# A change to a kernel

A Trainium2 kernel in raw Bass. Each change is traced through the code before it is run; then its result is given, and at the end why.

## The inputs

From the reference program:

~~~python
D_MODEL = 1024
BATCH = 1
SEQ = 512
DEPTH = 2
DEC_BATCH = 8
DEC_SEQ = 16
PAST_LEN = 1024
CHUNK = 64
N_META = 16
Q_BLOCK = 128
EPS = 1e-6
MLA_HEADS = 8
QK_NOPE = 64
QK_ROPE = 32
V_HEAD = 64
Q_LORA = 256
KV_LORA = 128
ROPE_THETA = 10000.0
HG_HEADS = 4
HG_DK = 128
HG_DV = 128
D_FF = 2816
CONV_W = 3
MLA_WIDTH = MLA_HEADS * V_HEAD
HG_KW = HG_HEADS * HG_DK
HG_WIDTH = HG_HEADS * HG_DV
MIX_WIDTH = MLA_WIDTH + HG_WIDTH
IN_WIDTH = Q_LORA + KV_LORA + QK_ROPE + 2 * HG_KW + 2 * HG_WIDTH
kernel_name = 'hymba_mla_hgrn2_convglu_stream_step'
_drawn_inputs = setup_inputs
def setup_inputs(seed: int = 0) -> dict:
    key = jax.random.key(seed)
    ks = jax.random.split(key, 26)
    f32 = jnp.float32
    def nrm(k, shape, scale=1.0):
        return jax.random.normal(k, shape, f32) * scale
    def gain(k, shape):
        return 1.0 + 0.05 * jax.random.normal(k, shape, f32)
    return {
        'x_prompt': nrm(ks[0], (BATCH, SEQ, D_MODEL)),
        'x_sample': nrm(ks[1], (DEC_BATCH, DEC_SEQ, D_MODEL)),
        'cache_kv_latent': nrm(ks[2], (DEPTH, DEC_BATCH, PAST_LEN, KV_LORA)),
        'cache_k_rope': nrm(ks[3], (DEPTH, DEC_BATCH, PAST_LEN, QK_ROPE)),
        'state_hgrn': nrm(ks[4], (DEPTH, DEC_BATCH, HG_HEADS, HG_DK, HG_DV), 0.5),
        'state_ffn_conv': nrm(ks[5], (DEPTH, DEC_BATCH, CONV_W - 1, D_FF)),
        'meta_tokens': nrm(ks[6], (N_META, D_MODEL)),
        'w_in': nrm(ks[7], (DEPTH, D_MODEL, IN_WIDTH), D_MODEL ** -0.5),
        'norm_mix_pre': gain(ks[8], (DEPTH, D_MODEL)),
        'norm_mix_post': gain(ks[9], (DEPTH, D_MODEL)),
        'q_norm': gain(ks[10], (DEPTH, Q_LORA)),
        'kv_norm': gain(ks[11], (DEPTH, KV_LORA)),
        'w_uq': nrm(ks[12], (DEPTH, Q_LORA, MLA_HEADS * (QK_NOPE + QK_ROPE)), Q_LORA ** -0.5),
        'w_uk': nrm(ks[13], (DEPTH, KV_LORA, MLA_HEADS, QK_NOPE), KV_LORA ** -0.5),
        'w_uv': nrm(ks[14], (DEPTH, KV_LORA, MLA_HEADS, V_HEAD), KV_LORA ** -0.5),
        'hg_lower_bounds': 1.0 + 0.1 * jax.random.normal(ks[15], (DEPTH, HG_KW), f32),
        'hg_out_norm': gain(ks[16], (DEPTH, HG_DV)),
        'w_out': nrm(ks[17], (DEPTH, MIX_WIDTH, D_MODEL), MIX_WIDTH ** -0.5),
        'norm_ffn_pre': gain(ks[18], (DEPTH, D_MODEL)),
        'norm_ffn_post': gain(ks[19], (DEPTH, D_MODEL)),
        'w_ffn_up': nrm(ks[20], (DEPTH, D_MODEL, 2 * D_FF), D_MODEL ** -0.5),
        'ffn_conv_w': nrm(ks[21], (DEPTH, CONV_W, D_FF), CONV_W ** -0.5),
        'ffn_conv_b': nrm(ks[22], (DEPTH, D_FF), 0.01),
        'w_ffn_down': nrm(ks[23], (DEPTH, D_FF, D_MODEL), D_FF ** -0.5),
        'final_norm': gain(ks[24], (D_MODEL,)),
    }
def setup_inputs(seed=0):
    import zlib
    import numpy as np
    out = dict(_drawn_inputs(seed))
    spreads = {}
    factors = {'q_norm': 4.356, 'ffn_conv_b': 6.862}
    for name, (base, spread) in spreads.items():
        noise = np.random.default_rng([zlib.crc32(name.encode()), seed]).standard_normal(out[name].shape)
        drawn = base * np.exp(spread * noise) if base else spread * noise
        out[name] = __import__('jax').numpy.asarray(drawn.astype(out[name].dtype))
    for name, factor in factors.items():
        out[name] = (out[name] * factor).astype(out[name].dtype)
    return out
~~~

## The kernel

This version passes the check below. Parts that the changes do not touch are left out, as marked.

~~~python
from contextlib import ExitStack
import numpy as np
import concourse.bass as bass
from concourse import mybir
F32 = mybir.dt.float32
F32R = mybir.dt.float32r
U8 = mybir.dt.uint8
BF16 = mybir.dt.bfloat16
ALU = mybir.AluOpType
ACT = mybir.ActivationFunctionType
AX_X = mybir.AxisListType.X
P = 128
D = 1024
KD = D // P
DEPTH = 2
META = 16
SEQ = 512
DB, DT = 8, 16
SAMP = DB * DT
PT = META + SEQ
T = PT + SAMP
HALF = T // 2
# ... lines 23 to 25 left out
HM, NOPE, ROPE, VH = 8, 64, 32, 64
QL, KL = 256, 128
HG = 4
FF = 2816
KF = FF // P
FH = KF // 2
# ... lines 32 to 35 left out
LEVELS = [64, 32, 16, 8, 4, 2, 1, 0]
MASK_AT = [0, 64, 128, 192, 520, 848, 1176, 1504, 1648]
W_PIECE = 1024
N_IN, N_UQ, N_OUT, N_UP, N_DOWN = 20, 2, KD, 2 * FH, FH
PIECES = N_IN + N_UQ + N_OUT + 2 * (N_UP + N_DOWN)
P_UQ = N_IN
P_OUT = P_UQ + N_UQ
P_UP = [P_OUT + N_OUT, P_OUT + N_OUT + N_UP + N_DOWN]
P_DOWN = [p + N_UP for p in P_UP]
RAW, SPL = 2, 3
# ... lines 46 to 49 left out
T_UK = T_UQ + HM
T_OUT = T_UK + HM // 2
T_UP = [T_OUT + KD, T_OUT + KD + 2 * FH + KD]
T_DOWN = [t + 2 * FH for t in T_UP]
TILES = T_DOWN[1] + KD
C_MIXPRE, C_MIXPOST, C_FFNPRE, C_FFNPOST = 0, 8, 16, 24
C_QN, C_KVN, C_HGN, C_LB0, C_LB1, C_FIN, C_CB, C_CW = 32, 34, 35, 36, 40, 44, 52, 74
NCOL = C_CW + 3 * KF
def build(nc, a):
# ... lines 59 to 62 left out
    with ctx:
        def S(name):
            if name not in sems:
                sems[name] = ctx.enter_context(nc.semaphore(name))
            return sems[name]
        X = sb(ctx, "X", [P, KD, T])
        Y = sb(ctx, "Y", [P, KD, T])
        Hh = sb(ctx, "Hh", [P, KD, T], F32R)
        Hl = sb(ctx, "Hl", [P, KD, T], F32R)
        wraw = sb(ctx, "wraw", [P, RAW, W_PIECE])
        whi = sb(ctx, "whi", [P, SPL, W_PIECE], F32R)
        wlo = sb(ctx, "wlo", [P, SPL, W_PIECE], F32R)
        ones = sb(ctx, "ones", [P, P])
# ... lines 76 to 79 left out
        cols = sb(ctx, "cols", [P, DEPTH, NCOL])
# ... lines 81 to 83 left out
        eps = sb(ctx, "eps", [P, 1])
# ... lines 85 to 87 left out
        acc = sb(ctx, "acc", [P, T])
        sq = sb(ctx, "sq", [P, 2, T])
        R = sb(ctx, "R", [P, T])
        R2 = sb(ctx, "R2", [P, T])
        tmp = sb(ctx, "tmp", [P, 2, T])
# ... lines 93 to 135 left out
        gh = sb(ff, "gh", [P, FH, T], F32R)
        gl = sb(ff, "gl", [P, FH, T], F32R)
# ... lines 138 to 140 left out
        cout = sb(ff, "cout", [P, KF, 2 + DB * 2])
        ff.close()
        def pb(name):
            return ctx.enter_context(nc.psum_tensor(name, [P, 1024], F32))
        G = [pb("G0"), pb("G1")]
        WA, WB = pb("WA"), pb("WB")
        def halves(ps, n=HALF, p0=0, p1=P):
            return ps[p0:p1, :].rearrange("p (a n) -> p a n", a=2)[:, :, 0:n]
        def two(ap, n=HALF):
# ... lines 150 to 156 stand in the diff
        def squares(n):
            l, i = divmod(n, N_NORM)
            return l * sum(NORM_SQ) + sum(NORM_SQ[:i])
        def by_pe(n):
            return n % N_NORM not in (N_MIXPOST, N_FFNPOST)
        adder = []
# ... lines 163 to 166 left out
        def sums(n):
            return sum(not by_pe(i) for i in range(n))
# ... lines 169 to 175 stand in the diff
            return p + 4 if p < T_LAT else p - T_LAT if p < N_IN else p
        def piece_end(g):
# ... lines 178 to 184 left out
            for hf in range(2):
                if P_UP[hf] <= p < P_DOWN[hf]:
                    return "tile", l * TILES + T_UP[hf] + p - P_UP[hf] + 1
                if P_DOWN[hf] <= p < P_DOWN[hf] + N_DOWN:
                    i = p - P_DOWN[hf]
# ... lines 190 to 198 stand in the diff
        def Pp(u):
            return R2[:, 0:PT] if u % 4 == 3 else Pp_[:, u % 4, :]
# ... lines 201 to 209 left out
        def hq(h): return Y[:, 4 * (h % 2) + 0, :]
        def hk(h): return Y[:, 4 * (h % 2) + 1, :]
# ... lines 212 to 223 stand in the diff
            def latents(l, b):
                sp.wait_ge(S("s_exp"), l * DB + b - 1)
                sp.dma_start(ckT[:, b % 2, :], a["ckT"][l, b]).then_inc(S(f"ck_in{b % 2}"), 16)
                sp.dma_start(cpe[64:96, b % 2, :], a["cpe"][l, b]).then_inc(S(f"ck_in{b % 2}"), 16)
            for g in range(DEPTH * PIECES):
# ... lines 229 to 236 left out
                if g >= RAW:
                    sp.wait_ge(S("w_split"), g - RAW + 1)
                sp.dma_start(wraw[:, g % RAW, :], a["wstream"][g // PIECES, stored(g % PIECES)])\
                    .then_inc(S(f"w_in{g % RAW}"), 16)
                if g == 0:
                    for k in range(1, KD, 2):
                        sp.dma_start(X[:, k, :], a["xT"][k]).then_inc(S(f"x_in{k}"), 16)
                if g == 1:
                    for t_, name in ((ones, "ones"), (ident, "ident"), (mask_f, "masks"), (reset_f, "reset"),
                                     (rope, "rope"), (ind_f, "ind")):
                        sp.dma_start(t_[:, :] if len(t_.shape) == 2 else t_[:, :, :], a[name]).then_inc(S("const"), 16)
        @block.gpsimd
# ... lines 249 to 258 stand in the diff
                pool.wait_ge(S("o"), n + 1)
                s3 = S0[:, h % 2, :].rearrange("p (b v) -> p b v", b=DB)
                pool.tensor_tensor(s3, s3, dec[:, :].rearrange("p (b a) -> p b a", a=1).broadcast_to([P, DB, P]),
                                   ALU.mult).then_inc(S("s0_decayed"), 1)
            def add_rotated(l, i):
                tt, h = l * TILES + T_UQ + i, Q_ORDER[i]
                pool.wait_ge(S(f"evac{tt % 2}"), slot_use(tt))
# ... lines 266 to 268 left out
            def split_out(l, heads):
                pool.wait_ge(S("tile"), l * TILES + T_UQ)
                for h in heads:
# ... lines 272 to 276 left out
                    pool.tensor_tensor(Hl[:, 4 + h, :], ob[:, h, :], Hh[:, 4 + h, :], ALU.subtract).then_inc(S("ob_split"), 1)
            def normalize(l):
                for u in range(1, NU):
# ... lines 280 to 282 left out
                    pool.tensor_tensor(pp, pp, mx[:, u % 4, 2:3].broadcast_to([P, n]), ALU.mult).then_inc(S("probs"), 1)
            for l in range(DEPTH):
# ... lines 285 to 292 left out
                for x in range(2):
                    if l or x:
                        pool.wait_ge(S("qpe"), 2 * l + x)
                    pool.tensor_copy((acc, R)[x][64:96, 0:512].rearrange("p (b h t) -> p h b t", h=HM, t=DT),
                                           Y[64:96, :, PT + 64 * x:PT + 64 * x + 64].rearrange("p h (b t) -> p h b t", t=DT))\
                        .then_inc(S("qpe"), 1)
# ... lines 299 to 306 stand in the diff
                return pe.matmul(out, lhsT, rhs, start=start, stop=stop, skip_group_check=True)
            def tr(out, in_):
                n = in_.shape[0]
                return pe.transpose(out, in_, ident[0:n, 0:n])
# ... lines 311 to 325 stand in the diff
                    m = mm(ps[:, 512 * x:512 * x + HALF], ones[:, :], sq[:, c % 2, HALF * x:HALF * x + HALF],
                           k == 0, k == NORM_SQ[n % N_NORM] - 1)
                m.then_inc(S("sq_summed"), 1)
            def tile_free(tt):
                if tt >= 2:
                    pe.wait_ge(S(f"evac{tt % 2}"), slot_use(tt) - 1)
            def tile(tt, chunks, rh, rl, ready=None, part=None, after=None):
                lo, hi = part or (0, len(chunks))
                if lo == 0:
                    tile_free(tt)
                for i in range(lo, hi):
                    g, c, k = chunks[i]
                    pe.wait_ge(S("w_split"), g + 1)
                    if ready is not None:
                        ready(k)
                    wh, wl = whi[:, g % SPL, c:c + P], wlo[:, g % SPL, c:c + P]
                    last = i == len(chunks) - 1
                    for x in range(2):
                        o = G[tt % 2][:, 512 * x:512 * x + HALF]
                        cs = slice(HALF * x, HALF * x + HALF)
                        mm(o, wl, rh[:, k, cs], i == 0, False)
                        mm(o, wh, rh[:, k, cs], False, False)
                        m = mm(o, wh, rl[:, k, cs], False, last)
                    if last:
                        m.then_inc(S("tile"), 1)
                    if c + P == W_PIECE and len(chunks) == FH and not last:
                        m.then_inc(S("w_mid"), 1)
                    if after is not None:
                        after(k)
# ... lines 355 to 360 stand in the diff
                if m:
# ... lines 362 to 369 left out
                bank = 512 * (lv % 2)
# ... lines 371 to 384 left out
                e.then_inc(S("A"), 1)
# ... lines 386 to 390 left out
            def turns(l, h):
                n = l * HG + h
                tv = l * TILES + T_HG + 4 * h
                pe.wait_ge(S(f"evac{tv % 2}"), slot_use(tv))
# ... lines 395 to 397 left out
                pe.wait_ge(S("rstd"), l * N_NORM + N_HG[h])
                to_tokens(WB, hk(h)).then_inc(S("k_turned"), 1)
            def state_sums(l, h):
# ... lines 401 to 409 left out
                mm(WA[:, 512:512 + P], ktok[0:META, 640:640 + P], vtok[0:META, 640:640 + P]).then_inc(S("dS"), 1)
# ... lines 411 to 428 left out
            def prompt_scores(l, u):
# ... lines 430 to 433 left out
                ps = (WA, G[0])[u % 2]
# ... lines 435 to 442 left out
            def prompt_turn(l, u):
                h, j = UNITS[u]
                ps, pp = (WB, G[1])[u % 2], Pp(u)
# ... lines 446 to 472 left out
            def sample_scores(l, b):
# ... lines 474 to 478 left out
                ps = (G[0], WA)[b % 2]
# ... lines 480 to 508 left out
            def sample_out(l, b):
# ... lines 510 to 515 left out
                for c in range(PC):
                    e = mm(o, ctok[:, b % 2, P * c:P * c + P], Pts[:, P * c:P * c + P], False, c == PC - 1)
# ... lines 518 to 531 stand in the diff
                    else:
                        in_tile(l, 6 + 4 * h + u // 4, (2 * (u % 4), 2 * (u % 4) + 2))
# ... lines 534 to 582 left out
                for i in range(5):
                    cs = slice(META + P * i, META + P * i + P) if i < 4 else slice(0, META)
                    if i == 2:
                        pe.wait_ge(S("rstd"), n0 + N_HG[HG - 1] + 1)
                    if i == 4:
                        pe.wait_ge(S("vt"), 5 * l + 1)
                    ps = (WA, WA, WB, WB, WA)[i]
                    c = (0, 512, 0, 512, 0)[i]
                    mm(ps[0:P if i < 4 else META, c:c + 512], kvn[:, cs], wA[:, 512:1024]).then_inc(S("values"), 1)
# ... lines 592 to 634 left out
                for h in range(HM):
                    e = mm(WA[0:VH, P * h:P * h + P], wA[:, 512 + VH * h:512 + VH * h + VH], OL[:, h, :])
                e.then_inc(S("oas"), 1)
# ... lines 638 to 658 stand in the diff
            def did(ins, name, at=None):
                count[name] = at or count.get(name, 0) + 1
                last[:] = [name]
                ins.then_inc(S(name), 1)
            def prev():
                if last:
                    act.wait_ge(S(last[0]), count[last[0]])
            def f(*args, **kw):
                prev()
                return act.activation(*args, **kw)
            def step(ins):
                did(ins, "act")
            act.dma_start(cols[:, :, :], a["cols"]).then_inc(S("cols_in"), 16)
            for k in range(0, KD, 2):
                act.dma_start(X[:, k, :], a["xT"][k]).then_inc(S(f"x_in{k}"), 16)
# ... lines 674 to 676 left out
            def square_x(n, k, src):
                c = squares(n) + k
                if c >= 2:
# ... lines 680 to 699 stand in the diff
            def take(tt, dst, src=None, func=ACT.Copy, **kw):
                act.wait_ge(S("tile"), tt + 1)
                return f(dst, halves(G[tt % 2]) if src is None else src, func, **kw)
            def evac(tt, ins):
                did(ins, f"evac{tt % 2}", slot_use(tt))
            def w_high(l, p):
                g = l * PIECES + p
                if g >= DEPTH * PIECES:
                    return
                act.wait_ge(S(f"w_in{g % RAW}"), 16 * (g // RAW + 1))
                if g >= SPL:
                    act.wait_ge(S(piece_end(g - SPL)[0]), piece_end(g - SPL)[1])
                did(f(whi[:, g % SPL, :], wraw[:, g % RAW, :], ACT.Copy), "w_hi")
            for l in range(DEPTH):
# ... lines 714 to 728 stand in the diff
                    act.dma_start(S0[:, i, :], a["s0"][l, i]).then_inc(S(f"s0_in{i}"), 16)
                def gates(h):
                    n, th = l * HG + h, t0 + T_HG + 4 * h
                    act.wait_ge(S(f"evac{(th + 2) % 2}"), slot_use(th + 2))
                    act.wait_ge(S(f"evac{(th + 3) % 2}"), slot_use(th + 3))
# ... lines 734 to 745 left out
                def exp_level(h, lv):
                    act.wait_ge(S("D"), (l * HG + h) * LV + lv + 1)
# ... lines 748 to 756 left out
                def latent_square(n, k, i, src):
                    act.wait_ge(S(f"evac{(t0 + T_LAT + i) % 2}"), slot_use(t0 + T_LAT + i))
# ... lines 759 to 847 left out
                for u in range(NU + 3):
                    if u < NU:
# ... lines 850 to 856 left out
                        else:
                            did(f(Pp(u)[:, 0:n], (WA, G[0])[u % 2][:, 0:n], ACT.Exp,
                                  bias=mx[:, u % 4, 0:1], accum_out=mx[:, u % 4, 1:2]), "exp")
# ... lines 860 to 871 left out
                for b in range(DB + 1):
                    if b < DB:
                        sl = b % 2
# ... lines 875 to 877 left out
                        step(f(Ps[:, sl, 0:PAST], (G[0], WA)[sl][:, :], ACT.Exp,
                               bias=ms[:, sl, 3:4], accum_out=ms[:, sl, 4:5]))
                        did(f(Ps[:, sl, PAST:PAST + DT], WB[:, 512 + DT * sl:512 + DT * sl + DT], ACT.Exp,
                          bias=ms[:, sl, 3:4], accum_out=ms[:, sl, 5:6]), "s_exp")
                    if b >= 1:
                        v = b - 1
                        for x in range(2):
# ... lines 885 to 887 left out
                            did(f(Pts[:, 512 * x:512 * x + 512], G[1][:, 512 * x:512 * x + 512], ACT.Copy), "s_Pt")
                        act.wait_ge(S("s_turned"), 3 * (l * DB + v + 1))
# ... lines 890 to 907 stand in the diff
                        w_high(l, P_UP[hf] + 2 * i + 2)
                        if i >= 1:
                            act.wait_ge(S("gv"), ff_)
                            if hf and i == 1:
                                act.wait_ge(S("tile"), t0 + T_DOWN[0] + KD)
                            did(f(gh[:, i - 1, :], tmp[:, (ff_ - 1) % 2, :], ACT.Copy), "gh")
                        if i < FH:
                            w_high(l, P_UP[hf] + 2 * i + 3)
                            act.wait_ge(S("conv"), ff_ + 1)
                            if ff_ >= 2:
                                act.wait_ge(S("gl"), ff_ - 1)
# ... lines 919 to 925 stand in the diff
                        elif hf == 0:
                            evac(tt, take(tt, two(Y[:, n, :])))
                        else:
# ... lines 929 to 945 stand in the diff
            def did(ins, name, at=None):
                count[name] = at or count.get(name, 0) + 1
                last[:] = [name]
                ins.then_inc(S(name), 1)
            def prev():
                if last:
                    dve.wait_ge(S(last[0]), count[last[0]])
# ... lines 953 to 957 left out
            tt_, ts, stt, cp = (op(k) for k in (dve.tensor_tensor, dve.tensor_scalar, dve.scalar_tensor_tensor,
                                                dve.tensor_copy))
            scan, fill, keep, rmax, rsum, recip, mark = (op(k) for k in (
                dve.tensor_tensor_scan, dve.memset, dve.copy_predicated, dve.reduce_max, dve.reduce_sum,
                dve.reciprocal, dve.engine_nop))
            def step(ins):
                did(ins, "dve")
            def evac(tt, ins):
                did(ins, f"evac{tt % 2}", slot_use(tt))
# ... lines 967 to 971 left out
            def add_square(n, k, first):
                c = squares(n) + k
                dve.wait_ge(S("sq"), c + 1)
                if first:
                    if sums(n):
                        dve.wait_ge(S("ssum"), sums(n))
# ... lines 978 to 980 left out
            def col(l, c):
                return cols[:, l, c:c + 1]
            def split_cq(l):
# ... lines 984 to 1008 stand in the diff
            def w_low(l, p):
                g = l * PIECES + p
                if g < DEPTH * PIECES:
                    dve.wait_ge(S("w_hi"), g + 1)
                    did(tt_(wlo[:, g % SPL, :], wraw[:, g % RAW, :], whi[:, g % SPL, :], ALU.subtract), "w_split")
# ... lines 1014 to 1028 left out
            def hg_take(l, h, lv):
                n, m, bank = (l * HG + h) * LV + lv, LEVELS[lv], 512 * (lv % 2)
                dve.wait_ge(S("A"), n + 1)
# ... lines 1032 to 1045 left out
                    did(keep(Am[:, 512:T], mk, WA[:, 0:T - 512]), "A_taken")
            for l in range(DEPTH):
# ... lines 1048 to 1056 stand in the diff
                    for lv, m in enumerate(LEVELS):
                        c, f = MASK_AT[lv], mask_f[:, lv // 4, P * (lv % 4):P * (lv % 4) + P]
# ... lines 1059 to 1073 left out
                dve.wait_ge(S("rstd"), n0 + N_MIXPRE + 1)
# ... lines 1075 to 1098 left out
                def finish(h):
                    dve.wait_ge(S("rstd"), n0 + N_HG[h] + 1)
                    did(tt_(ob[:, h, :], ob[:, h, :], R2[:, :], ALU.mult), "ob")
                    did(mark(), "R2_used")
                def take_tile(h, u):
# ... lines 1104 to 1106 left out
                    if i == T_LAT + 3:
                        dve.wait_ge(S("tile"), t0 + i + 1)
# ... lines 1109 to 1200 left out
                for i in range(5):
                    dve.wait_ge(S("values"), 5 * l + i + 1)
                    ps = (WA, WA, WB, WB, WA)[i]
# ... lines 1204 to 1213 left out
                for u in range(NU + 4):
                    if u < NU:
                        j = UNITS[u][1]
                        ps = (WA, G[0])[u % 2]
# ... lines 1218 to 1252 left out
                for b in range(DB + 2):
                    sl = b % 2
# ... lines 1255 to 1270 left out
                for par in range(2):
                    rows = slice(64 * par, 64 * par + 64)
                    o = WA[0:VH, :].rearrange("p (g a t) -> p a g t", g=4, a=2)[:, par, :, :]
                    step(cp(Hh[rows, 0:4, PT:T], o))
                    e = tt_(Hl[rows, 0:4, PT:T], o, Hh[rows, 0:4, PT:T], ALU.subtract)
# ... lines 1276 to 1288 stand in the diff
                for hf in range(2):
                    for i in range(FH + 1):
# ... lines 1291 to 1293 left out
                        if i >= 1:
                            dve.wait_ge(S("gh"), ff_)
                            did(tt_(gl[:, i - 1, :], tmp[:, (ff_ - 1) % 2, :], gh[:, i - 1, :], ALU.subtract), "gl")
                        if i < FH:
# ... lines 1298 to 1302 left out
                            ps = G[tt % 2]
# ... lines 1304 to 1315 left out
                        if i < FH:
# ... lines 1317 to 1322 left out
                            step(tt_(d, halves(G[tt % 2]), d, ALU.mult))
                            did(mark(), "gv")
# ... lines 1325 to 1331 stand in the diff
                        elif hf:
                            dve.wait_ge(S("tile"), tt + 1)
                            step(tt_(two(Y[:, n, :]), two(Y[:, n, :]), halves(G[tt % 2]), ALU.add))
# ... lines 1335 to 1349 stand in the diff
    tokens = np.concatenate([x["meta_tokens"], x["x_prompt"][0], x["x_sample"].reshape(SAMP, D)], 0)
    ins["xT"] = tokens.T.reshape(KD, P, T)
# ... lines 1352 to 1358 left out
    base = QL + KL + ROPE
    for h in range(HG):
        for part in (2, 1, 0, 3):
# ... lines 1362 to 1374 left out
        for hf in range(2):
# ... lines 1376 to 1388 left out
    def col(v):
        return v.reshape(v.shape[0], -1, P)
# ... lines 1391 to 1446 left out
~~~

## The check

Each version is built for the chip and then run in the instruction-level simulator with its race detector on. The run must end, and the outputs must be finite and agree with the reference within bounds. A version can fail by a data race, a semaphore race, a deadlock, NaN or inf, wrong values, a read of memory that it has not written, or a refusal by the build. The simulator fills memory that was never written with NaN and refuses most reads of bytes that still belong to an earlier tile.

## Change 1, to the kernel above

~~~diff
--- before.py
+++ after.py
@@ -150,7 +150,7 @@
             return ap.rearrange("p (a n) -> p a n", n=n)
         def samples(ap, w=DT):
             return ap.rearrange("p (b t) -> p b t", t=w)
-        NORM_SQ = [KD, 1, 1, 1, 2, 1, 1, KD, KD, KD]
+        NORM_SQ = [0, 1, 1, 1, 2, 1, 1, KD, 0, KD]
         N_NORM = len(NORM_SQ)
         N_MIXPRE, N_CQ, N_CKV, N_MIXPOST, N_FFNPRE, N_FFNPOST = 0, 4, 5, 7, 8, 9
         N_HG = [1, 2, 3, 6]
@@ -169,7 +169,7 @@
         def sq_free(c):
             return adder[c - 2]
         LV = len(LEVELS)
-        SPLITS = 2 * KD + 2
+        SPLITS = 4 * KD + 2
         def slot_use(tt):
             return tt // 2 + 1
         def stored(p):
@@ -190,9 +190,9 @@
                     if i == N_DOWN - 1:
                         return "tile", l * TILES + T_DOWN[hf] + KD
                     return "w_mid", (2 * l + hf) * (N_DOWN - 1) + i + 1
-        def down_ends():
-            ends = [((8 * i + 7, 0), (0, i)) for i in range(N_DOWN - 1)]
-            ends += [((FH * n + FH - 1, 1), (n, None)) for n in range(KD)]
+        def down_ends(hf):
+            ends = [((8 * i + 7, 0), (0, i)) for i in range(N_DOWN - 1 - 2 * hf)]
+            ends += [((FH * n + FH - 1, 1), (n, None)) for n in range(KD - 2 * hf)]
             return [e for _, e in sorted(ends)]
         UNITS = [(0, -1)] + [(h, j) for h in range(HM) for j in range(4)]
         NU = len(UNITS)
@@ -212,12 +212,13 @@
         def hG(h): return Y[:, 4 * (h % 2) + 2, :]
         def hv(h): return Y[:, 4 * (h % 2) + 3, :]
         N_CONST = 6
-        def outer(n):
-            l, i = divmod(n, N_NORM)
-            return 4 * l + (0 if i == 0 else i - N_MIXPOST + 1)
         def inner(n):
             l, i = divmod(n, N_NORM)
             return (N_MIXPOST - 1) * l + i - 1
+        def cols_of(x):
+            return slice(HALF * x, HALF * x + HALF)
+        def bank(ps, x):
+            return ps[:, 512 * x:512 * x + HALF]
         block = ctx.enter_context(nc.Block())
         @block.sync
         def _(sp):
@@ -249,10 +250,6 @@
         def _(pool):
             pool.memset(zero[:, :], 0.0).then_inc(S("zero"), 1)
             pool.wait_ge(S("zero"), 1)
-            def residual(r):
-                for k in range(KD):
-                    pool.wait_ge(S("dx"), r * KD + k + 1)
-                    pool.tensor_tensor(X[:, k, :], X[:, k, :], tmp[:, k % 2, :], ALU.add).then_inc(S("x"), 1)
             def decay_state(l, h):
                 n = l * HG + h
                 pool.wait_ge(S("dec"), n + 1)
@@ -299,8 +296,6 @@
                 pool.wait_ge(S("qpe"), 2 * l + 2)
                 normalize(l)
                 split_out(l, range(HG))
-                residual(2 * l)
-                residual(2 * l + 1)
         @block.tensor
         def _(pe):
             def mm(out, lhsT, rhs, start=True, stop=True):
@@ -311,15 +306,16 @@
             def norm_sum(n, ps):
                 sem, c = adder[squares(n + 1) - 1]
                 pe.wait_ge(S(sem), c)
-                pe.wait_ge(S("rstd"), n)
-                for x in range(2):
-                    m = mm(ps[:, 512 * x:512 * x + HALF], ones[:, :], acc[:, HALF * x:HALF * x + HALF])
-                m.then_inc(S("ssum"), 1)
+                mm(bank(ps, 1), ones[:, :], acc[:, cols_of(1)]).then_inc(S("ssum"), 1)
+            def norm_sum_a(r, ps):
+                pe.wait_ge(S("acc_a"), r)
+                mm(bank(ps, 0), ones[:, :], acc[:, cols_of(0)]).then_inc(S("ssum_a"), 1)
+            def square_half(i, x, k):
+                pe.wait_ge(S("sqh"), 2 * KD * i + KD * x + k + 1)
+                mm(bank(WA, x), ones[:, :], sq[:, k % 2, cols_of(x)], k == 0, k == KD - 1).then_inc(S("sqh_summed"), 1)
             def square_sum(n, k, ps=WA):
                 c = squares(n) + k
-                if k == 0 and n == 0:
-                    pe.wait_ge(S("const"), 16 * N_CONST)
-                elif k == 0:
+                if k == 0:
                     pe.wait_ge(S("rstd"), n)
                 pe.wait_ge(S("sq"), c + 1)
                 for x in range(2):
@@ -355,6 +351,45 @@
             def in_tile(l, i, part=None, ready=None, after=None):
                 g = l * PIECES + i
                 tile(l * TILES + i, [(g, k * P, k) for k in range(KD)], Hh, Hl, ready, part, after)
+            def half_tile(tt, chunks, rh, rl, x, part, done):
+                for i in range(*part):
+                    g, c, k = chunks[i]
+                    pe.wait_ge(S("w_split"), g + 1)
+                    wh, wl = whi[:, g % SPL, c:c + P], wlo[:, g % SPL, c:c + P]
+                    o, last = bank(G[tt % 2], x), i == len(chunks) - 1
+                    mm(o, wl, rh[:, k, cols_of(x)], i == 0, False)
+                    mm(o, wh, rh[:, k, cols_of(x)], False, False)
+                    m = mm(o, wh, rl[:, k, cols_of(x)], False, last)
+                    if last and done:
+                        m.then_inc(S(done), 1)
+                    if x and c + P == W_PIECE and len(chunks) == FH and not last:
+                        m.then_inc(S("w_mid"), 1)
+            def last_two(tt, chunks, rh, rl, r):
+                n = len(chunks[0])
+                tile_free(tt)
+                tile_free(tt + 1)
+                half_tile(tt, chunks[0], rh, rl, 0, (0, n), "half_a")
+                half_tile(tt + 1, chunks[1], rh, rl, 0, (0, n), "half_a")
+                half_tile(tt, chunks[0], rh, rl, 1, (0, n // 2 + 1), None)
+                norm_sum_a(r, WA)
+                half_tile(tt, chunks[0], rh, rl, 1, (n // 2 + 1, n), "tile")
+                half_tile(tt + 1, chunks[1], rh, rl, 1, (0, n), "tile")
+            def first_two(tt, g, base, i, halves_free, between):
+                for x in range(2):
+                    if x:
+                        tile_free(tt)
+                        tile_free(tt + 1)
+                    elif halves_free:
+                        pe.wait_ge(S(halves_free[0]), halves_free[1])
+                    for k in range(KD):
+                        pe.wait_ge(S("hl"), base + KD * x + k + 1)
+                        for j in range(2):
+                            half_tile(tt + j, [(g + j, c * P, c) for c in range(KD)], Hh, Hl, x, (k, k + 1),
+                                      "tile" if x else None)
+                        if i == x == k == 0:
+                            pe.wait_ge(S("const"), 16 * N_CONST)
+                        square_half(i, x, k)
+                        between(x, k)
             def level(l, h, lv):
                 n = (l * HG + h) * LV + lv
                 m = LEVELS[lv]
@@ -518,14 +553,16 @@
                 e.then_inc(S("s_oa"), 1)
             for l in range(DEPTH):
                 g0, t0, n0 = l * PIECES, l * TILES, l * N_NORM
-                in_tile(l, 0, None, lambda k: pe.wait_ge(S("hl"), l * SPLITS + k + 1),
-                        lambda k: square_sum(n0 + N_MIXPRE, k))
-                for i in range(1, 6):
+                def sum_ffn_out(x, k):
+                    if l and not x and k == 6:
+                        norm_sum(n0 - N_NORM + N_FFNPOST, WA)
+                first_two(t0, g0, l * SPLITS, 2 * l, ("y2a", 2 * l) if l else None, sum_ffn_out)
+                for i in range(2, 6):
                     in_tile(l, i)
                 def queries(i):
                     g, h = g0 + P_UQ + i // 4, Q_ORDER[i]
                     tile(t0 + T_UQ + i, [(g, 256 * (h % 4) + k * P, k) for k in range(2)], cqh, cql,
-                         lambda k: pe.wait_ge(S("hl"), l * SPLITS + KD + 2))
+                         lambda k: pe.wait_ge(S("hl"), l * SPLITS + 2 * KD + 2))
                 def fill(h, u):
                     if h + 1 == HG and u >= 8:
                         queries(u - 8)
@@ -638,21 +675,29 @@
                 out_tile(1, (0, 4))
                 for n in range(2):
                     out_tile(n, (4, KD))
-                for n in range(2, KD):
+                for n in range(2, KD - 2):
                     out_tile(n)
-                norm_sum(n0 + N_MIXPOST, WA)
+                last_two(t0 + T_OUT + KD - 2, [[(g0 + P_OUT + n, k * P, k) for k in (4, 5, 6, 7, 0, 1, 2, 3)]
+                                               for n in (KD - 2, KD - 1)], Hh, Hl, 2 * l + 1)
+                def sum_mix_out(x, k):
+                    if not x and k == 5:
+                        norm_sum(n0 + N_MIXPOST, WA)
+                first_two(t0 + T_UP[0], g0 + P_UP[0], l * SPLITS + 2 * KD + 2, 2 * l + 1, ("evac_a", 2 * l + 2), sum_mix_out)
                 for hf in range(2):
                     for i in range(2 * FH):
-                        tile(t0 + T_UP[hf] + i, [(g0 + P_UP[hf] + i, k * P, k) for k in range(KD)], Hh, Hl,
-                             (lambda k: pe.wait_ge(S("hl"), l * SPLITS + KD + 2 + k + 1)) if hf == i == 0 else None,
-                             after=(lambda k: square_sum(n0 + N_FFNPRE, k)) if hf == i == 0 else None)
-                    for n in range(KD):
-                        tile(t0 + T_DOWN[hf] + n,
-                             [(g0 + P_DOWN[hf] + (FH * n + k) // 8, (FH * n + k) % 8 * P, k) for k in range(FH)], gh, gl,
+                        if hf or i >= 2:
+                            tile(t0 + T_UP[hf] + i, [(g0 + P_UP[hf] + i, k * P, k) for k in range(KD)], Hh, Hl)
+                    def down(n):
+                        return [(g0 + P_DOWN[hf] + (FH * n + k) // 8, (FH * n + k) % 8 * P, k) for k in range(FH)]
+                    for n in range(KD - 2 * hf):
+                        tile(t0 + T_DOWN[hf] + n, down(n), gh, gl,
                              (lambda k: pe.wait_ge(S("gl"), l * KF + hf * FH + k + 1)) if n == 0 else None)
-                norm_sum(n0 + N_FFNPOST, WA)
-            for k in range(KD):
-                square_sum(DEPTH * N_NORM, k)
+                last_two(t0 + T_DOWN[1] + KD - 2, [down(KD - 2), down(KD - 1)], gh, gl, 2 * l + 2)
+            for x in range(2):
+                for k in range(KD):
+                    square_half(2 * DEPTH, x, k)
+                    if not x and k == 6:
+                        norm_sum(DEPTH * N_NORM - 1, WA)
         @block.scalar
         def _(act):
             count, last = {}, []
@@ -680,20 +725,33 @@
                     act.wait_ge(S(sq_free(c)[0]), sq_free(c)[1])
                 did(f(sq[:, c % 2, :], src, ACT.Square), "sq")
             def rstd(n, ps, width, dst):
-                if by_pe(n):
-                    act.wait_ge(S("sq_summed"), adder[squares(n + 1) - 1][1])
-                else:
-                    act.wait_ge(S("ssum"), sums(n) + 1)
-                used, before = ("R_used", outer(n)) if dst is R else ("R2_used", inner(n))
-                if before:
-                    act.wait_ge(S(used), before)
+                act.wait_ge(S("sq_summed"), adder[squares(n + 1) - 1][1])
+                if inner(n):
+                    act.wait_ge(S("R2_used"), inner(n))
                 step(f(two(dst[:, :]), halves(ps), ACT.Ln, scale=1.0 / width, bias=eps[:, 0:1]))
                 did(f(dst[:, :], dst[:, :], ACT.Exp, scale=-0.5), "rstd")
-            def split_x(l, n, c_w, ready):
-                for k in range(KD):
-                    ready(k)
-                    did(f(Hh[:, k, :], X[:, k, :], ACT.Copy, scale=cols[:, l, c_w + k:c_w + k + 1]), "hh")
-                    square_x(n, k, X[:, k, :])
+            def rstd_half(x, last):
+                step(f(R[:, cols_of(x)], bank(WA, x), ACT.Ln, scale=1.0 / D, bias=eps[:, 0:1]))
+                did(f(R[:, cols_of(x)], R[:, cols_of(x)], ACT.Exp, scale=-0.5), last)
+            def rstd_post_a(r):
+                act.wait_ge(S("ssum_a"), r)
+                act.wait_ge(S("R_used"), r)
+                rstd_half(0, "rstd_a")
+            def rstd_post_b(r):
+                act.wait_ge(S("ssum"), r)
+                rstd_half(1, "rstd")
+            def rstd_pre(i):
+                act.wait_ge(S("sqh_summed"), 2 * KD * (i + 1))
+                rstd_half(0, "act")
+                rstd_half(1, "rstd")
+            def square_xh(i, x, k):
+                u = 2 * KD * i + KD * x + k
+                if u >= 2:
+                    act.wait_ge(S("sqh_summed"), u - 1)
+                did(f(sq[:, k % 2, cols_of(x)], X[:, k, cols_of(x)], ACT.Square), "sqh")
+            def split_xh(l, i, c_w, x, k):
+                did(f(Hh[:, k, cols_of(x)], X[:, k, cols_of(x)], ACT.Copy, scale=cols[:, l, c_w + k:c_w + k + 1]), "hh")
+                square_xh(i, x, k)
             def hi_part(n, dst, src):
                 act.wait_ge(S("hf"), n + 1)
                 did(f(dst, src, ACT.Copy), "hh")
@@ -714,15 +772,17 @@
                 t0, n0 = l * TILES, l * N_NORM
                 if l == 0:
                     w_high(0, 0)
-                    split_x(l, n0 + N_MIXPRE, C_MIXPRE, lambda k: act.wait_ge(S(f"x_in{k}"), 16))
-                    w_high(0, 1)
+                    for x in range(2):
+                        for k in range(KD):
+                            act.wait_ge(S(f"x_in{k}"), 16)
+                            split_xh(l, 0, C_MIXPRE, x, k)
+                            if not x and not k:
+                                w_high(0, 1)
                     act.wait_ge(S("lbd"), 1)
                     did(f(lbs[:, 1, 0, :], lbs[:, 0, 0, :], ACT.Sigmoid), "lb_sig")
                     did(f(lbs[:, 1, 1, :], lbs[:, 0, 0, :], ACT.Sigmoid, scale=-1.0), "lb_sig")
-                else:
-                    split_x(l, n0 + N_MIXPRE, C_MIXPRE, lambda k: act.wait_ge(S("x"), (2 * l - 1) * KD + k + 1))
                 exp_table()
-                rstd(n0 + N_MIXPRE, WA, D, R)
+                rstd_pre(2 * l)
                 w_high(l, 2)
                 act.dma_start(wA[:, :], a["wA"][l]).then_inc(S("wA_in"), 16)
                 for i in range(2):
@@ -890,18 +950,45 @@
                         act.wait_ge(S("s_Pt"), 3 * (l * DB + v) + 2)
                         did(f(Pts[0:DT, 8 * P:9 * P], WB[0:DT, 0:P], ACT.Copy), "s_Pt")
                 act.wait_ge(S("out"), 32 * (l + 1))
-                for n in range(KD):
+                def out_square(n, sl, name):
+                    c, tt = squares(n0 + N_MIXPOST) + n, t0 + T_OUT + n
+                    did(f(two(sq[:, c % 2, :])[:, sl, :], halves(G[tt % 2])[:, sl, :], ACT.Square), name)
+                def out_copy(n, sl, name):
+                    tt = t0 + T_OUT + n
+                    did(f(two(Y[:, n, :])[:, sl, :], halves(G[tt % 2])[:, sl, :], ACT.Copy), name, None if name == "evac_a" else slot_use(tt))
+                A, B, AB = slice(0, 1), slice(1, 2), slice(0, 2)
+                for n in range(KD - 2):
                     tt = t0 + T_OUT + n
                     c = squares(n0 + N_MIXPOST) + n
+                    act.wait_ge(S("tile"), tt + 1)
                     act.wait_ge(S(sq_free(c)[0]), sq_free(c)[1])
-                    did(take(tt, two(sq[:, c % 2, :]), func=ACT.Square), "sq")
-                    evac(tt, f(two(Y[:, n, :]), halves(G[tt % 2]), ACT.Copy))
-                    if n + 1 < KD:
-                        w_high(l, SPL + P_OUT + n)
-                rstd(n0 + N_MIXPOST, WA, D, R)
-                split_x(l, n0 + N_FFNPRE, C_FFNPRE, lambda k: act.wait_ge(S("x"), 2 * l * KD + k + 1))
+                    out_square(n, AB, "sq")
+                    out_copy(n, AB, f"evac{tt % 2}")
+                    w_high(l, SPL + P_OUT + n)
+                for n in (KD - 2, KD - 1):
+                    c = squares(n0 + N_MIXPOST) + n
+                    act.wait_ge(S("half_a"), 4 * l + n - KD + 3)
+                    act.wait_ge(S(sq_free(c)[0]), sq_free(c)[1])
+                    out_square(n, A, "sqa")
+                    out_copy(n, A, "evac_a")
+                rstd_post_a(2 * l + 1)
+                def out_b(n):
+                    tt = t0 + T_OUT + n
+                    act.wait_ge(S("tile"), tt + 1)
+                    out_square(n, B, "sq")
+                    out_copy(n, B, f"evac{tt % 2}")
+                out_b(KD - 2)
+                w_high(l, SPL + P_OUT + KD - 2)
+                for x in range(2):
+                    for k in range(KD):
+                        act.wait_ge(S("x"), 4 * KD * l + KD * x + k + 1)
+                        split_xh(l, 2 * l + 1, C_FFNPRE, x, k)
+                        if not x and k == 2:
+                            out_b(KD - 1)
+                        if not x and k == KD - 2:
+                            rstd_post_b(2 * l + 1)
                 act.dma_start(cst[:, :], a["cst"][l]).then_inc(S("cst_in"), 16)
-                rstd(n0 + N_FFNPRE, WA, D, R)
+                rstd_pre(2 * l + 1)
                 for hf in range(2):
                     for i in range(FH + 1):
                         ff_ = l * KF + hf * FH + i
@@ -919,7 +1006,7 @@
                             d = tmp[:, ff_ % 2, :]
                             did(f(d[:, 0:PT], cc[:, 0:PT], ACT.Silu), "act")
                             did(f(samples(d[:, PT:T]), samples(cc[:, 2 + PT:EXT], DT + 2)[:, :, 0:DT], ACT.Silu), "silu")
-                    for n, i in down_ends():
+                    for n, i in down_ends(hf):
                         tt = t0 + T_DOWN[hf] + n
                         if i is not None:
                             w_high(l, P_DOWN[hf] + i + SPL)
@@ -929,17 +1016,42 @@
                             act.wait_ge(S("y2"), l * KD + n + 1)
                             square_x(n0 + N_FFNPOST, n, Y[:, n, :])
                 exp_table()
-                rstd(n0 + N_FFNPOST, WA, D, R)
-                act.dma_start(a["o_conv"][l], cout[:, :, :]).then_inc(S("conv_out"), 16)
+                for n in (KD - 2, KD - 1):
+                    c = squares(n0 + N_FFNPOST) + n
+                    act.wait_ge(S("y2a"), 2 * l + n - KD + 3)
+                    act.wait_ge(S(sq_free(c)[0]), sq_free(c)[1])
+                    did(f(sq[:, c % 2, cols_of(0)], Y[:, n, cols_of(0)], ACT.Square), "sqa")
+                rstd_post_a(2 * l + 2)
+                w_high(l + 1, 0)
+                def ffn_out_b(n):
+                    c = squares(n0 + N_FFNPOST) + n
+                    act.wait_ge(S("y2"), l * KD + n + 1)
+                    did(f(sq[:, c % 2, cols_of(1)], Y[:, n, cols_of(1)], ACT.Square), "sq")
+                for x in range(2):
+                    for k in range(KD):
+                        act.wait_ge(S("x"), 4 * KD * l + 2 * KD + KD * x + k + 1)
+                        if l + 1 < DEPTH:
+                            split_xh(l + 1, 2 * l + 2, C_MIXPRE, x, k)
+                        else:
+                            square_xh(2 * l + 2, x, k)
+                        if not x and k == 1:
+                            ffn_out_b(KD - 2)
+                        if not x and k == 2:
+                            w_high(l + 1, 1)
+                        if not x and k == 5:
+                            ffn_out_b(KD - 1)
+                        if not x and k == KD - 1:
+                            rstd_post_b(2 * l + 2)
+                            act.dma_start(a["o_conv"][l], cout[:, :, :]).then_inc(S("conv_out"), 16)
                 act.wait_ge(S("conv_out"), 16 * (l + 1))
-            for k in range(KD):
-                act.wait_ge(S("x"), (2 * DEPTH - 1) * KD + k + 1)
-                square_x(DEPTH * N_NORM, k, X[:, k, :])
-            rstd(DEPTH * N_NORM, WA, D, R)
-            for k in range(KD):
-                act.wait_ge(S("y_out"), k + 1)
-                act.dma_start(a["o_y"][k], Y[:, k, :]).then_inc(S("out"), 16)
-            act.wait_ge(S("out"), 16 * (2 * DEPTH + KD))
+            for x in range(2):
+                act.wait_ge(S("sqh_summed"), 4 * KD * DEPTH + KD * (x + 1))
+                rstd_half(x, "rstd_end")
+            for x in range(2):
+                for k in range(KD):
+                    act.wait_ge(S("y_out"), KD * x + k + 1)
+                    act.dma_start(a["o_y"][k, :, cols_of(x)], Y[:, k, cols_of(x)]).then_inc(S("out"), 16)
+            act.wait_ge(S("out"), 16 * (2 * DEPTH + 2 * KD))
         @block.vector
         def _(dve):
             count, last = {}, []
@@ -984,25 +1096,33 @@
                 for k in range(2):
                     did(stt(tmp[:, k, :], (hv(HG - 2), hk(HG - 2))[k], col(l, C_QN + k), R2[:, :], ALU.mult, ALU.mult), "hf")
                 for k in range(2):
-                    dve.wait_ge(S("hh"), l * SPLITS + KD + k + 1)
+                    dve.wait_ge(S("hh"), l * SPLITS + 2 * KD + k + 1)
                     did(tt_(cql[:, k, :], tmp[:, k, :], cqh[:, k, :], ALU.subtract), "hl")
-            def rest_of_x(l, base, c_w, k):
-                dve.wait_ge(S("hh"), base + k + 1)
-                did(stt(Hl[:, k, :], X[:, k, :], col(l, c_w + k), Hh[:, k, :], ALU.mult, ALU.subtract), "hl")
+            def rest_of_xh(l, base, c_w, x, k):
+                dve.wait_ge(S("hh"), base + KD * x + k + 1)
+                did(stt(Hl[:, k, cols_of(x)], X[:, k, cols_of(x)], col(l, c_w + k), Hh[:, k, cols_of(x)],
+                        ALU.mult, ALU.subtract), "hl")
             def rotate(tt, dst, scale=1.0, slot=0):
                 ps = G[tt % 2]
                 step(stt(two(tmp[64:96, slot, :]), halves(ps, HALF, 96, P), scale, two(rope[96:P, :]), ALU.mult, ALU.mult))
                 evac(tt, stt(two(dst), halves(ps, HALF, 64, 96), scale, two(rope[64:96, :]), ALU.mult, ALU.mult))
-            def residual(l, n, c_w, r, then):
-                dve.wait_ge(S("rstd"), n + 1)
-                for k in range(KD + 2):
+            def residual_half(l, c_w, x, then):
+                for k in range(KD + 1):
                     if k < KD:
-                        if k >= 2:
-                            dve.wait_ge(S("x"), r * KD + k - 1)
-                        did(stt(tmp[:, k % 2, :], Y[:, k, :], col(l, c_w + k), R[:, :], ALU.mult, ALU.mult), "dx")
-                    if k >= 2 and then:
-                        then(k - 2)
-                did(mark(), "R_used")
+                        t_ = tmp[:, k % 2, cols_of(x)]
+                        step(tt_(t_, Y[:, k, cols_of(x)], R[:, cols_of(x)], ALU.mult))
+                        did(stt(X[:, k, cols_of(x)], t_, col(l, c_w + k), X[:, k, cols_of(x)], ALU.mult, ALU.add), "x")
+                    if k:
+                        then(x, k - 1)
+            def add_square_a(n, k, r):
+                c = squares(n) + k
+                dve.wait_ge(S("sqa"), 2 * r + k - KD + 1)
+                did(tt_(acc[:, cols_of(0)], acc[:, cols_of(0)], sq[:, c % 2, cols_of(0)], ALU.add),
+                    "acc_a" if k + 1 == KD else "dve")
+            def add_square_b(n, k):
+                c = squares(n) + k
+                dve.wait_ge(S("sq"), c + 1)
+                did(tt_(acc[:, cols_of(1)], acc[:, cols_of(1)], sq[:, c % 2, cols_of(1)], ALU.add), "sq_added")
             def scaled(tt, dst):
                 dve.wait_ge(S("tile"), tt + 1)
                 evac(tt, tt_(two(dst), halves(G[tt % 2]), two(R[:, :]), ALU.mult))
@@ -1048,9 +1168,12 @@
                 t0, n0 = l * TILES, l * N_NORM
                 if l == 0:
                     w_low(0, 0)
+                    rest_of_xh(l, 0, C_MIXPRE, 0, 0)
+                    w_low(0, 1)
+                    for k in range(1, KD):
+                        rest_of_xh(l, 0, C_MIXPRE, 0, k)
                     for k in range(KD):
-                        rest_of_x(l, 0, C_MIXPRE, k)
-                    w_low(0, 1)
+                        rest_of_xh(l, 0, C_MIXPRE, 1, k)
                     dve.wait_ge(S("const"), 16 * N_CONST)
                     step(cp(reset[:, :], reset_f))
                     step(rsum(ind[:, :], ind_f.rearrange("p (b a) -> p a b", a=2), AX_X))
@@ -1276,13 +1399,25 @@
                     if par == 0:
                         step(e)
                 did(e, "oas_taken")
-                for n in range(KD):
+                for n in range(KD - 2):
                     add_square(n0 + N_MIXPOST, n, n == 0)
-                    if n + 1 < KD:
-                        w_low(l, SPL + P_OUT + n)
+                    w_low(l, SPL + P_OUT + n)
+                for n in (KD - 2, KD - 1):
+                    add_square_a(n0 + N_MIXPOST, n, 2 * l + 1)
+                dve.wait_ge(S("rstd_a"), 2 * l + 1)
+                dve.wait_ge(S("evac_a"), 2 * l + 2)
+                def rest_for_ffn(x, k):
+                    rest_of_xh(l, l * SPLITS + 2 * KD + 2, C_FFNPRE, x, k)
+                    if not x and k == 0:
+                        w_low(l, SPL + P_OUT + KD - 2)
+                    if not x and k == 1:
+                        add_square_b(n0 + N_MIXPOST, KD - 2)
+                    if not x and k == 4:
+                        add_square_b(n0 + N_MIXPOST, KD - 1)
+                residual_half(l, C_MIXPOST, 0, rest_for_ffn)
+                dve.wait_ge(S("rstd"), n0 + N_MIXPOST + 1)
                 dve.wait_ge(S(f"evac{(t0 + T_OUT + KD - 1) % 2}"), slot_use(t0 + T_OUT + KD - 1))
-                residual(l, n0 + N_MIXPOST, C_MIXPOST, 2 * l,
-                         lambda k: rest_of_x(l, l * SPLITS + KD + 2, C_FFNPRE, k))
+                residual_half(l, C_MIXPOST, 1, rest_for_ffn)
                 dve.wait_ge(S("rstd"), n0 + N_FFNPRE + 1)
                 step(fill(ax[:, :, 0:2], 0.0))
                 dve.wait_ge(S("cst_in"), 16 * (l + 1))
@@ -1325,7 +1460,7 @@
                             evac(tt, mark())
                     if hf:
                         did(mark(), "R_used")
-                    for n, i in down_ends():
+                    for n, i in down_ends(hf):
                         tt = t0 + T_DOWN[hf] + n
                         if i is not None:
                             w_low(l, P_DOWN[hf] + i + SPL)
@@ -1335,15 +1470,40 @@
                             did(mark(), "y2")
                             evac(tt, mark())
                             add_square(n0 + N_FFNPOST, n, n == 0)
-                if l + 1 < DEPTH:
-                    residual(l, n0 + N_FFNPOST, C_FFNPOST, 2 * l + 1,
-                             lambda k: rest_of_x(l + 1, (l + 1) * SPLITS, C_MIXPRE, k))
-                else:
-                    residual(l, n0 + N_FFNPOST, C_FFNPOST, 2 * l + 1,
-                             None)
-            dve.wait_ge(S("rstd"), DEPTH * N_NORM + 1)
-            for k in range(KD):
-                did(stt(Y[:, k, :], X[:, k, :], col(0, C_FIN + k), R[:, :], ALU.mult, ALU.mult), "y_out")
+                for n in (KD - 2, KD - 1):
+                    dve.wait_ge(S("half_a"), 4 * l + 2 + n - KD + 3)
+                    did(tt_(Y[:, n, cols_of(0)], Y[:, n, cols_of(0)], bank(G[(t0 + T_DOWN[1] + n) % 2], 0), ALU.add), "y2a")
+                for n in (KD - 2, KD - 1):
+                    add_square_a(n0 + N_FFNPOST, n, 2 * l + 2)
+                dve.wait_ge(S("rstd_a"), 2 * l + 2)
+                def ffn_out_b(n):
+                    tt = t0 + T_DOWN[1] + n
+                    dve.wait_ge(S("tile"), tt + 1)
+                    step(tt_(Y[:, n, cols_of(1)], Y[:, n, cols_of(1)], bank(G[tt % 2], 1), ALU.add))
+                    did(mark(), "y2")
+                    evac(tt, mark())
+                def rest_for_next(x, k):
+                    if l + 1 < DEPTH:
+                        rest_of_xh(l + 1, (l + 1) * SPLITS, C_MIXPRE, x, k)
+                    if not x and k == 0:
+                        ffn_out_b(KD - 2)
+                        w_low(l + 1, 0)
+                    if not x and k == 2:
+                        add_square_b(n0 + N_FFNPOST, KD - 2)
+                    if not x and k == 3:
+                        w_low(l + 1, 1)
+                    if not x and k == 4:
+                        ffn_out_b(KD - 1)
+                    if not x and k == 5:
+                        add_square_b(n0 + N_FFNPOST, KD - 1)
+                residual_half(l, C_FFNPOST, 0, rest_for_next)
+                dve.wait_ge(S("rstd"), n0 + N_FFNPOST + 1)
+                residual_half(l, C_FFNPOST, 1, rest_for_next)
+            for x in range(2):
+                dve.wait_ge(S("rstd_end"), x + 1)
+                for k in range(KD):
+                    did(stt(Y[:, k, cols_of(x)], X[:, k, cols_of(x)], col(0, C_FIN + k), R[:, cols_of(x)],
+                            ALU.mult, ALU.mult), "y_out")
 def layouts(x):
     f = np.float32
     ins = {}
~~~

### Trace

1. The diff, in order.
- `NORM_SQ`: entries 0 and 8 become 0. This shifts `squares`, `adder` and the `sq` slots.
- `SPLITS` goes from 18 to 34, which sets the `hh` and `hl` counts.
- `down_ends(hf)`: for `hf=1`, two weight prefetches and two tiles leave the loop.
- `outer` is removed; `cols_of` and `bank` are added.
- Pool: `residual`, `dx` and the pool's `x` are removed.
- PE: `norm_sum` by halves, `norm_sum_a`, `square_half` (WA banks, `sqh`, `sqh_summed`), `half_tile`, `last_two`, `first_two`.
- ACT: `rstd_half`, `rstd_post_a/b`, `rstd_pre`, `square_xh`, `split_xh`, halved output copies (`sqa`, `evac_a`), moved `w_high` calls, halved stores.
- DVE: `rest_of_xh`, `residual_half` (now writes X and increments `x`), `add_square_a/b`, `y2a`, moved `w_low` calls, halved final scaling.

2. Counts. The sum of `NORM_SQ` is 7+8+0+8 = 23. MIXPOST begins at c=7 and FFNPOST at c=15 in layer 0; in layer 1 they begin at 30 and 38. For n=6,7 in MIXPOST of layer 0, c=13,14, so the `sq` slots are 1,0. `sq` is incremented once per c (the B half for the last two), so `add_square_b` waiting for c+1 = 14, 15 agrees. `sqa` at r=1 is 1,2 and at r=2 is 3,4; `half_a` is 1,2 then 3,4. These agree.

3. R. Can `rstd_pre` overwrite R while DVE still reads it? It waits `sqh_summed >= 2*KD*(i+1)`. The last of those squares needs the last `x`, which DVE raises after its last read of R in `residual_half`. `R_used` now has two printed or implied marks per layer in place of four, and `rstd_post_a(r)` waits r. The mark after MIXPRE is in lines left out, but the count fits. Closed as far as the printed lines go.

4. PSUM banks. HALF = 656/2 = 328, so `bank(ps,0)` is columns 0..327 and `bank(ps,1)` is 512..839. One bank is 512 fp32 columns, so the two halves are in different banks. While PE writes half 1 of G in `last_two`, ACT reads half 0; the Trainium skill's PSUM page says that accesses to different banks run clean. `first_two` at x=0 waits `evac_a >= 2l+2` or `y2a >= 2l`, after the half-0 readers, and at x=1 it calls `tile_free`. WA bank 0 is rewritten by `square_half(i,0,0)` only after `sqh`, which ACT raises after `rstd_post_a` has read it. Bank 1 is rewritten at x=1 after `rstd_post_b`. Closed.

5. Operand hazards on Hh. Does `split_xh` for the FFN overwrite Hh half 0 while PE reads it? ACT has waited for both `half_a` increments, and `last_two` then reads only half 1. At x=1 ACT has passed `out_b(KD-1)`, which waits `tile`. Closed.

6. Start of layer 0. PE `first_two` at k=0 runs j=0 and j=1, waiting `w_split` 1 and 2, and only afterwards `square_half(0,0,0)`. ACT: `w_high(0,0)`, `split_xh` k=0, `w_high(0,1)`, then k=1. DVE: `w_low(0,0)`, rest of k=0, `w_low(0,1)`. Piece 1 is split before any wait on `sqh_summed`, since `if u >= 2` first bites at k=2. No cycle.

7. The mix output of layer 0. `first_two` needs pieces UP+0 and UP+1. `w_high` reaches P_OUT+8 = UP+0 in the loop at n=5, and P_OUT+9 = UP+1 right after `out_b(KD-2)`, before the x loop. DVE `w_low` for UP+1 comes in `rest_for_ffn` at k=0, and its `w_hi` is already done. PE passes k=0 and raises `sqh_summed` to 17; ACT at k=2 has u=18 and waits 17. This closes. `norm_sum` at k=5 needs `add_square_b(KD-1)` from DVE at k=4, which needs `out_b(KD-1)` from ACT at k=2; `rstd_post_b` comes at k=6. No cycle.

8. The down tiles with `last_two`. Tile 6 covers chunks 66..76 (pieces 8, 9) and tile 7 covers 77..87 (pieces 9, 10). `whi` has SPL = 3 slots, exactly enough. Piece 10 reuses the slot of piece 7, whose last chunk 63 lies in tile 5. The `down_ends(1)` loop runs i = 0..7, and i=7 loads P_DOWN[1]+10. `w_mid` for piece 8 comes at chunk 71 (i=5 of tile 6, x=1), inside the part (0, 6). PE reaches the end of `last_two` once `acc_a` is given.

9. The prefetch for the next layer. P_DOWN[1]+11 = PIECES, so the dropped i=8 and i=9 were pieces 0 and 1 of layer 1. They are now `w_high(l + 1, 0)` after `rstd_post_a`, and `w_high(l + 1, 1)` inside the x=0 loop under `k == 2`. Can layer 1's `first_two` then start its first k, as in steps 6 and 7?
- PE, layer 1, x=0, k=0: `hl` arrives. j=0 waits `w_split >= PIECES + 1`, which DVE gives at k=0. j=1 waits `w_split >= PIECES + 2`. Only after both does `square_half(2, 0, 0)` raise `sqh_summed` from 32 to 33.
- ACT, l=0, i = 2l+2 = 2: k=0 has u=32 and waits `sqh_summed >= 31`; k=1 has u=33 and waits 32. Both pass, since i=0 and i=1 gave 32.
- ACT, k=2: `split_xh` writes Hh and raises `hh`, then calls `square_xh` with u=34, which executes `act.wait_ge(S("sqh_summed"), u - 1)`, a wait for 33.
- The call `w_high(l + 1, 1)` stands after `split_xh` in that iteration, so it is behind this wait on the same queue.

10. Could another line supply piece 1? `w_low(l + 1, 1)` is called on DVE at k=3 and waits `w_hi >= g + 1`, which only `w_high` for that piece raises. DVE in fact halts sooner: `rest_of_xh` at k=3 waits `hh` of k=3, which ACT has not issued. The printed `w_high(l,2)` in layer 1 comes after the whole loop. `in_tile` gives PE no bypass, since it comes after `first_two`, whose `half_tile` waits `pe.wait_ge(S("w_split"), g + 1)` unconditionally. `sqh_summed` is raised only by `square_half`.

11. The cycle is therefore ACT (needs `sqh_summed` 33) → PE (needs `w_split` PIECES+2) → DVE (needs ACT's later `hh` and `w_hi`) → ACT. No timing avoids it: every edge is a semaphore wait in fixed queue order.

12. Remaining places, briefly. With l=1 at the end there is no `first_two`; PE runs `square_half(2*DEPTH, x, k)` directly without weights, so that loop has no such edge. On the pool, the removed `residual` also took its waits on `x`. Its next writes to `acc` and R follow waits in lines left out, so those cannot be settled. The final stores count KD per half and 2*KD in all, which agrees.

13. Weighing. Counts, banks and buffer halves closed in steps 2 to 8. The unseen pool order is only a possibility and would bite in layer 1 beyond the stall. The cycle of step 11 is certain at the boundary from layer 0 to layer 1, where piece 1's conversion sits one square too late. The forecast is a deadlock, with ACT, PE and DVE waiting on each other.

Verdict before the run: it deadlocks (chance of passing: 3 in 100).

### Result

The version deadlocked.

~~~text
DeadlockException: Deadlock detected!
simulate(): machine quiescent with 15 timeline(s) still parked — deadlock:
  Core 0: PE waits for DVE, DVE waits for ACT, ACT waits for PE.
  Core 0: PE is stuck at I-7696 (Matmult, kernel.py:302): w_split (Sem107) is 97 and must be >= 98. DVE I-20860 (TensorTensor, kernel.py:1068) would add 1, but comes 3 instructions after I-20856, where DVE is stuck; 94 more instructions would add to it.
  Core 0: DVE is stuck at I-20856 (EventSemaphore, just before kernel.py:1068): hh (Sem189) is 37 and must be >= 38. ACT I-16404 (Activation, kernel.py:713) would add 1, but comes 5 instructions after I-16396, where ACT is stuck; 30 more instructions would add to it.
  Core 0: ACT is stuck at I-16396 (EventSemaphore, just before kernel.py:713): sqh_summed (Sem130) is 32 and must be >= 33. PE I-7700 (Matmult, kernel.py:302) would add 1, but comes 3 instructions after I-7696, where PE is stuck; 47 more instructions would add to it.
  Core 0: SP is stuck at I-289 (DMACopy, kernel.py:240): w_split (Sem107) is 97 and must be >= 98. DVE I-20860 (TensorTensor, kernel.py:1068) would add 1, but comes 3 instructions after I-20856, where DVE is stuck; 94 more instructions would add to it.
  Co
~~~

## Trying a fix

Steps 9 to 11 found this cycle: PE lacks `w_split` 98, DVE lacks `hh` 38, ACT lacks `sqh_summed` 33. The repair tried here moves both halves of piece 1's conversion: `w_high` before ACT's k=2 square, and `w_low` before DVE's k=3 `hh` wait. The printed message is cut.

~~~diff
--- before.py
+++ after.py
@@ -1037,5 +1037,5 @@
                         if not x and k == 1:
                             ffn_out_b(KD - 2)
-                        if not x and k == 2:
+                        if not x and k == 1:
                             w_high(l + 1, 1)
                         if not x and k == 5:
@@ -1491,5 +1491,5 @@
                     if not x and k == 2:
                         add_square_b(n0 + N_FFNPOST, KD - 2)
-                    if not x and k == 3:
+                    if not x and k == 1:
                         w_low(l + 1, 1)
                     if not x and k == 4:
~~~

At k=1 ACT needs only `sqh_summed` 32, and DVE then raises `w_split` to 98 without needing a later `hh`. The earlier `w_high` waits for piece 9's `w_mid`, which PE raises in `last_two` without either call. Increment order and slots stay the same. The main risk is a race or stall in layer 1 that the deadlock hid, especially where the pool writes `acc` and `R` behind left-out waits. Chance of passing: 80 in 100.

The patched version passed the check.

The patched version passed, so the run confirms that the cycle is gone and that no race or stall in layer 1 lay behind it in the simulator; it was not run on a chip. The patch cures the fault without adding order. It gives up the later places of the two conversions, at k=2 and k=3. The hunks were tried only together, so no run proves either one alone.

## Why change 1 failed

The rule comes from the code: a wait holds back all that follows it on its queue, so a step that another engine needs before it can meet that wait has to stand ahead of it.

Before the change, `down_ends()` converted pieces 0 and 1 at i=8 and i=9, ahead of the next layer's squares, and PE's first tile needed only piece 0.

A chip would hang too; the Trainium skill's page on debugging hangs names unsatisfiable semaphore waits as a cause.

The trace in hindsight. Step 9 decided it, and steps 10 and 11 closed the cycle.

Step 12 is false in "also took its waits on `x`": the removed pool `residual` waited on `dx` and raised `x`.

Step 13's "one square too late" covers only ACT. The DVE `w_low` at k=3 also stood too late, behind that iteration's wait on `hh`.

Step 3 (the `R_used` mark after MIXPRE) and step 12 (pool writes to `acc` and R) rested partly on left-out lines. The patched version leaves them unchanged and the simulator raised nothing there.

To carry over. When weight conversions are threaded into a loop whose squares wait on a sum from PE, check that each weight PE needs before its first such sum is converted, on both ACT and DVE, ahead of the first wait that depends on that sum.
